# A change to a kernel

A Trainium2 kernel in Tile. Each change is traced through the code before it is run; then its result is given, and at the end why.

## The inputs

From the reference program:

~~~python
D_MODEL = 2048
BATCH = 1
SEQ = 256
DEPTH = 2
N_MIXERS = 4
HEAD_DIM = 128
GROUP_WIDTH = D_MODEL // N_MIXERS
MIX_WIDTH = N_MIXERS * GROUP_WIDTH
N_HEADS = GROUP_WIDTH // HEAD_DIM
Q_BLOCK = 128
ROPE_THETA = 10000.0
RMS_EPS = 1e-6
NEG_INF = -1e30
CMP_LEN = 32
CMP_STRIDE = 16
CMP_HIDDEN = HEAD_DIM
SEL_LEN = 64
SEL_TOPN = 16
WINDOW = 512
FORCED_BONUS = 1e6
MLA_Q_RANK = 384
MLA_KV_RANK = 128
MLA_NOPE = 128
MLA_ROPE = 64
MLA_V = 128
IN_WIDTH = sum(width for _, width in IN_SPLITS)
kernel_name = "hybrid_sb_nsa_fox_mla_layer"
_drawn_inputs = setup_inputs
def setup_inputs(seed: int = 0) -> dict:
    key = jax.random.key(seed)
    ks = jax.random.split(key, 17)
    f32 = jnp.float32
    def normal(k, shape, scale):
        return jax.random.normal(k, shape, f32) * scale
    def gain(k, shape):
        return 1.0 + 0.02 * jax.random.normal(k, shape, f32)
    flat = CMP_LEN * HEAD_DIM
    return {
        "x": normal(ks[0], (BATCH, SEQ, D_MODEL), 1.0),
        "pre_norm_g": gain(ks[1], (DEPTH, D_MODEL)),
        "post_norm_g": gain(ks[2], (DEPTH, D_MODEL)),
        "w_in": normal(ks[3], (DEPTH, D_MODEL, IN_WIDTH), D_MODEL ** -0.5),
        "b_in": normal(ks[4], (DEPTH, IN_WIDTH), 0.02),
        "w_out": normal(ks[5], (DEPTH, MIX_WIDTH, D_MODEL), MIX_WIDTH ** -0.5),
        "fox_forget_bias": jax.random.uniform(ks[6], (DEPTH, N_HEADS), f32, 1.0, 4.0),
        "nsa_cmp_pos_k": normal(ks[7], (DEPTH, CMP_LEN, HEAD_DIM), 0.02),
        "nsa_cmp_w1_k": normal(ks[8], (DEPTH, flat, CMP_HIDDEN), flat ** -0.5),
        "nsa_cmp_w2_k": normal(ks[9], (DEPTH, CMP_HIDDEN, HEAD_DIM), CMP_HIDDEN ** -0.5),
        "nsa_cmp_pos_v": normal(ks[10], (DEPTH, CMP_LEN, HEAD_DIM), 0.02),
        "nsa_cmp_w1_v": normal(ks[11], (DEPTH, flat, CMP_HIDDEN), flat ** -0.5),
        "nsa_cmp_w2_v": normal(ks[12], (DEPTH, CMP_HIDDEN, HEAD_DIM), CMP_HIDDEN ** -0.5),
        "mla_q_norm_g": gain(ks[13], (DEPTH, MLA_Q_RANK)),
        "mla_w_uq": normal(ks[14], (DEPTH, MLA_Q_RANK, N_HEADS * (MLA_NOPE + MLA_ROPE)), MLA_Q_RANK ** -0.5),
        "mla_kv_norm_g": gain(ks[15], (DEPTH, MLA_KV_RANK)),
        "mla_w_ukv": normal(ks[16], (DEPTH, MLA_KV_RANK, N_HEADS * (MLA_NOPE + MLA_V)), MLA_KV_RANK ** -0.5),
    }
def setup_inputs(seed=0):
    import zlib
    import numpy as np
    out = dict(_drawn_inputs(seed))
    spreads = {}
    factors = {'nsa_cmp_pos_k': 64.0, 'nsa_cmp_pos_v': 20.152, 'mla_q_norm_g': 8.0, 'mla_kv_norm_g': 8.0}
    for name, (base, spread) in spreads.items():
        noise = np.random.default_rng([zlib.crc32(name.encode()), seed]).standard_normal(out[name].shape)
        drawn = base * np.exp(spread * noise) if base else spread * noise
        out[name] = jnp.asarray(drawn.astype(out[name].dtype))
    for name, factor in factors.items():
        out[name] = (out[name] * factor).astype(out[name].dtype)
    return out
~~~

## The kernel

This version passes the check below. Parts that the changes do not touch are left out, as marked.

~~~python
from collections import deque
import numpy as np
import concourse.bass as bass
import concourse.bacc as bacc
import concourse.tile as tile
from concourse import mybir
from concourse.bass_utils import run_bass_kernel_spmd
F32 = mybir.dt.float32
F32R = mybir.dt.float32r
AF = mybir.ActivationFunctionType
OP = mybir.AluOpType
AX = mybir.AxisListType
# ... lines 13 to 15 left out
P = 128
L = 2
H = 4
NK = D // P
# ... lines 20 to 25 left out
NSA_Q, NSA_KC, NSA_KW, NSA_G = 2048, 2560, 3072, 3340
FOX_Q, FOX_K, FOX_V, FOX_F, FOX_G = 3852, 4364, 4876, 5388, 5392
MLA_C, MLA_KR, MLA_G = 5904, 6416, 6480
CST = {}
# ... lines 30 to 37 left out
NCST = _layout()
def _constants():
    f = np.float32
    c = np.zeros((P, NCST), f)
# ... lines 42 to 64 left out
    put("cadd", np.where(ok, 0.0, NEG).transpose(1, 0, 2))
    put("cmul", ok.astype(f).transpose(1, 0, 2))
    put("ntri", np.where(i[:, None] >= i[None, :], -1.0, 0.0))
    put("nones", -np.ones((P, P)))
    put("tri1", np.concatenate([(i[:, None] <= i[None, :]).astype(f), np.ones((P, P))], 1))
    put("rep", (i[:, None] % 32 == i[None, :] % 32).astype(f))
    sel = np.zeros((P, 4))
    for h in range(4):
        sel[h, h] = 1.0
        sel[32 + h, h] = 1.0
    put("sel", sel)
# ... lines 76 to 82 stand in the diff
MAJOR = 6
class Timed:
    def __init__(self, kr, eng, key, base, per):
        self.kr, self.eng, self.key, self.base, self.per = kr, eng, key, base, per
    def __getattr__(self, name):
        f = getattr(self.eng, name)
        if name == "dma_start":
            return f
        def call(out, *args, **kw):
            n = 1
            for d in out.shape[1:]:
                n *= d
            self.kr.count(self.key, self.base + self.per * n)
            return f(out, *args, **kw)
        return call
class Done:
    def __init__(self, kr):
        self.kr, self.t = kr, {}
    def add(self, key):
        self.t[key] = self.kr.dep + 100
    def at(self, key):
        return self.t.get(key, float("inf"))
class Queue:
    def __init__(self, kr, eng):
        self.kr, self.eng = kr, eng
        self.issued = self.moved = 0.0
    def dma_start(self, out, src):
        n = 4
        for d in out.shape:
# ... lines 112 to 118 stand in the diff
        self.vector = Timed(kr, nc.vector, "v", 75, 1.04)
        self.scalar = Timed(kr, nc.scalar, "s", 170, 0.75)
        self.gpsimd = Timed(kr, nc.gpsimd, "g", 150, 1.6)
        self.tensor, self.sync = nc.tensor, Queue(kr, nc.sync)
class Stream:
    RAW, BUFS = 3, 8
    def __init__(self, kr):
        self.kr = kr
        self.specs = []
        self.spare = 2
        self.side = deque()
        self.raw = {}
        self.parts = {}
        self.ready, self.came, self.end = {}, {}, {}
        self.loaded = self.his = self.los = self.used = self.freed = 0
    def add(self, srcs):
        self.specs.append(srcs)
    def load(self):
        kr = self.kr
        raw = kr.raw.tile([P, 2, 512], F32, name="raw")
        off = 0
        for s in self.specs[self.loaded]:
            n = s.shape[-1]
            if self.loaded:
                kr.nc.sync.dma_start(raw[:, :, off:off + n], s)
            else:
                for kk in range(2):
# ... lines 146 to 152 stand in the diff
    def loads(self):
        while self.loaded < len(self.specs) and self.loaded - self.los // 2 < self.RAW:
            self.load()
    def hi(self):
        kr = self.kr
        p, kk = divmod(self.his, 2)
        while self.loaded <= p:
            self.load()
        if kk == 0:
            hi = kr.whi.tile([P, 2, 512], F32R, name="whi")
            lo = kr.wlo.tile([P, 2, 512], F32R, name="wlo")
            self.parts[p] = (hi, lo)
        raw, w = self.raw[p]
        kr.now(self.came[p])
# ... lines 167 to 169 left out
    def lo(self):
        kr = self.kr
        p, kk = divmod(self.los, 2)
        raw, w = self.raw[p]
        hi, lo = self.parts[p]
        kr.now(self.ready.pop(self.los))
# ... lines 176 to 178 left out
        if kk == 1:
            del self.raw[p]
            self.loads()
    def tick(self, n=1):
        top = 2 * min(self.freed + self.BUFS - self.spare, len(self.specs))
        for _ in range(n):
# ... lines 185 to 189 left out
    def here(self):
        p = self.his // 2
        return p in self.came and self.came[p] <= max(self.kr.pt, self.kr.clk["s"]) + 200
# ... lines 193 to 198 left out
        self.kr.pt = max(self.kr.pt, self.end[2 * p], self.end[2 * p + 1] - 600)
        self.used += 1
        return self.parts[p]
    def free(self, n=1):
        for _ in range(n):
            del self.parts[self.freed]
            self.freed += 1
class Kernel:
    def __init__(self, nc, tc, a, pools):
# ... lines 208 to 214 left out
        self.done = Done(self)
        self.cols_of, self.ncols_of, self.ci = {}, {}, {}
        self.hcat, self.turn = {}, {}
    def pump(self, ns):
        self.pt += ns
        self.step()
        self.ws.tick()
    def now(self, at=0.0):
        self.dep = max(self.pt, at)
    def count(self, key, ns):
        self.clk[key] = max(self.clk[key], self.dep) + ns
        self.dep = self.clk[key] + 60
    def behind(self, key):
        return self.clk[key] - self.pt
    def step(self):
# ... lines 230 to 233 left out
        for i, task in enumerate(self.tasks):
            if task[0] <= self.pt and not (slow and not task[3]):
                self.now()
# ... lines 237 to 246 left out
    def spawn(self, gen, urgent=False):
        task = [self.pt, None, False, urgent]
        task[1] = gen(task)
        self.tasks.append(task)
# ... lines 251 to 254 left out
        task[2] = False
        self.free[tag] -= 1
    def give(self, tag):
        self.freed.append((self.dep + 100, tag))
    def until(self, task, key):
        while not self.done.at(key) <= self.pt:
            task[2] = True
            yield 0
        task[2] = False
    def finish(self, key=None):
        n = 0
        while self.tasks if key is None else not self.done.at(key) <= self.pt:
            if not self.step():
                self.ws.tick()
                self.pt += 100
            n += 1
            assert n < 5000, key
# ... lines 272 to 277 stand in the diff
        nc.vector.memset(self.ident, 1.0)
        nc.gpsimd.affine_select(self.ident, self.ident, pattern=[[1, P]], compare_op=OP.is_equal, fill=0.0,
                                base=0, channel_multiplier=-1)
        self.mhalf = self.one.tile([P, 2], F32, name="mhalf")
        nc.gpsimd.memset(self.mhalf, -0.5)
        self.cst = self.one.tile([P, NCST], F32, name="cst")
        self.fcb = self.one.tile([64, S], F32, name="fcb")
        nc.vector.memset(self.fcb, 1.0)
        self.fca = self.one.tile([64, S], F32, name="fca")
        nc.vector.memset(self.fca, 1.0)
        self.lfp = self.one.tile([P, 2, 64], F32, name="lfp")
        nc.vector.memset(self.lfp, 0.0)
    def c(self, name):
        a, b = CST[name]
        return self.cst[:, a:b]
# ... lines 293 to 309 left out
    def slot(self, name):
        return self.big.tile([P, 1024], F32, name=name, tag="big")
# ... lines 312 to 317 left out
    def rsqrt(self, out, ss, width, rest=None):
        nc = self.nc
        n = ss.shape[-1]
        nc.gpsimd.tensor_scalar(out, ss, 1.0 / width, EPS if rest is None else rest, op0=OP.mult, op1=OP.add)
        nc.gpsimd.tensor_tensor(out, out, self.mhalf[:, :n], op=OP.pow)
    def part_sums(self, ss):
# ... lines 324 to 327 left out
        nc.gpsimd.tensor_scalar(r, r, 1.0 / D, EPS, op0=OP.mult, op1=OP.add)
# ... lines 329 to 332 left out
    def sigmoid(self, e, x):
        nc = self.nc
        nc.scalar.activation(e, x, AF.Exp, scale=-1.0)
        nc.scalar.activation(e, e, AF.Ln, bias=1.0)
        nc.scalar.activation(e, e, AF.Exp, scale=-1.0)
    def gcols(self, l):
        nc = self.nc
        rows = self.zp.tile([NK, P], F32, name="grow", bufs=1)
        nc.sync.dma_start(rows, self.a["pre_norm_g"][l].rearrange("(k p) -> k p", p=P))
        def turn(task):
            yield 4000
            yield from self.take(task, "op")
            tp = self.bank("op")
            nc.tensor.transpose(tp[:, :NK], rows, self.ident[:NK, :NK])
# ... lines 347 to 350 left out
            self.done.add((l, "gcol"))
        self.spawn(turn)
    def part(self, x, i):
        return x[i // 2][:, (i % 2) * 512:(i % 2 + 1) * 512]
    def turning(self, l, t, xt, new=None, after=None, came=None):
        nc = self.nc
        def steps(task):
            if new is not None:
                yield from new[0]()
                new[1](0)
            yield 0
            for i in range(4):
                if new is not None and i < 3:
# ... lines 364 to 368 left out
                x = self.part(xt, i)
                if came is not None:
                    yield max(0, came[t, i] - self.pt)
                yield from self.take(task, "sp")
# ... lines 373 to 377 left out
                self.now()
                for k in range(4):
                    kk = i * 4 + k
                    h = self.hcat[kk // 2][:, kk % 2, :]
                    hl.append((h[:, t * P:(t + 1) * P], h[:, S + t * P:S + (t + 1) * P]))
                    nc.scalar.activation(hl[k][0], ps[:, k * P:(k + 1) * P], AF.Copy, scale=g[:, kk:kk + 1])
                for k in range(4):
                    kk = i * 4 + k
                    nc.vector.scalar_tensor_tensor(hl[k][1], ps[:, k * P:(k + 1) * P], g[:, kk:kk + 1],
                                                   hl[k][0].bitcast(F32), op0=OP.mult, op1=OP.subtract)
# ... lines 388 to 394 stand in the diff
        if after is not None:
            after()
        ss = self.sm.tile([P, 4], F32, name="ni_ss")
        for i in range(4):
            junk = self.t512("junk")
            nc.scalar.activation(junk, self.part(xt, i), AF.Square, accum_out=ss[:, i:i + 1])
            yield 0
        if t == 0:
            self.rc_next = self.zp.tile([P, 2], F32, name="rc", bufs=2)
            self.rr_next = self.zp.tile([P, S], F32, name="rr", bufs=2)
        r = self.rc_next[:, t:t + 1]
        self.rsqrt(r, ss[:, 3:4], D, self.part_sums(ss))
        yield 0
        rep = self.t256("rep")[:, :P]
        nc.vector.tensor_copy(rep, r.to_broadcast([P, P]))
        yield 0
        yield from self.take(task, "op")
        tp = self.bank("op")
        nc.tensor.transpose(tp[:, :P], rep, self.ident)
        self.pe(107)
        nc.vector.tensor_copy(self.rr_next[:, t * P:(t + 1) * P], tp[:, :P])
        self.give("op")
        self.done.add(("r", l, t))
    def w_in(self, l, cols):
        win = self.a["w_in"]
        for ks in range(NK // 2):
            self.ws.add([win[l, ks * 256:(ks + 1) * 256, c0:c0 + n].rearrange("(k p) c -> p k c", p=P)
                         for c0, n in cols])
    def w_out(self, l):
        wo = self.a["w_out"]
        for c in range(4):
            for g, hp in ORDER:
                r = (ROW0[g] + hp * 2) * P
                self.ws.add([wo[l, r:r + 2 * P, c * 512:(c + 1) * 512].rearrange("(k p) c -> p k c", p=P)])
    def all_weights(self):
        for l in range(L):
            for c in CHUNKS:
                self.w_in(l, c)
            self.w_out(l)
    def accs(self, n):
        r = []
        for _ in range(n):
            m = self.mm.tile([P, 512], F32, name="mm")
            r.append(m)
        return r
    def chunk(self, blocks, evac):
        acc = [self.accs(1 if b[0] == "T" else 2) for b in blocks]
        for ks in range(NK // 2):
            last = ks == NK // 2 - 1
            hi, lo = self.ws.get()
            for i, (b, row) in enumerate(zip(blocks, acc)):
                if b[0] == "T":
                    self.mm_t(row[0], hi, lo, b[1], ks)
                    if last:
                        evac(i, 0, row[0])
                else:
                    for t in range(2):
                        self.mm_k(row[t][:, :b[2]], self.h_at(ks, t), hi, lo, b[1], b[2], ks == 0, last)
                        if last:
                            evac(i, t, row[t])
            self.ws.free()
    def first_chunk(self, l, cols):
        w = sum(n for _, n in cols)
        major = MAJOR if l else 0
        acc = self.accs(2)
        dst = self.slot("kgrp").rearrange("p (t c) -> p t c", t=2)
        held = []
        def run(ks, t):
            self.finish(("h", l, t, ks // 2))
            self.mm_k(acc[t][:, :w], self.h_at(ks, t), *held[ks], 0, w, ks == 0, ks == NK // 2 - 1)
        for ks in range(NK // 2):
            if ks == major:
                for k in range(major):
                    run(k, 1)
                    self.ws.free()
            self.finish(("h", l, 0, ks // 2))
            held.append(self.ws.get())
            run(ks, 0)
            if ks >= major:
                run(ks, 1)
                self.ws.free()
        self.ws.spare = 2
        bias = self.k_bias(l, cols)
        def out(task):
            for t in range(2):
                yield from self.until(task, ("r", l, t))
# ... lines 481 to 483 left out
            self.done.add((l, "cq"))
        self.spawn(out, urgent=True)
        return dst
    def k_out(self, dst, acc, t, bias):
        self.now()
        self.nc.vector.scalar_tensor_tensor(dst, acc, self.rc[:, t:t + 1], bias, op0=OP.mult, op1=OP.add)
# ... lines 490 to 501 left out
    def mm_k(self, o, h, hi, lo, off, n, first, last):
        nc = self.nc
        for kk in range(2):
            hh, hl = h[0][:, kk, :], h[1][:, kk, :]
            nc.tensor.matmul(o, hh, hi[:, kk, off:off + n], start=(first and kk == 0), stop=False)
            nc.tensor.matmul(o, hh, lo[:, kk, off:off + n], start=False, stop=False)
            nc.tensor.matmul(o, hl, hi[:, kk, off:off + n], start=False, stop=(last and kk == 1))
            self.pump(n * 1.266)
    def evac_t(self, dst, acc):
        nc = self.nc
        self.now()
        t = self.t256("evt")
# ... lines 514 to 526 stand in the diff
                    nc.scalar.activation(d, d, AF.Identity, bias=self.cols[:, bias0 + i:bias0 + i + 1],
                                         scale=1.0 if scale is None else scale)
                self.done.add((l, bias0, i))
            self.spawn(rest, urgent=True)
        self.chunk([("T", i * P) for i in range(4)], evac)
        if gate is not None:
            def silu(task):
                for hp in range(2):
                    sl = slice(hp * 512, (hp + 1) * 512)
                    for hh in range(2):
                        yield from self.until(task, (l, bias0, hp * 2 + hh))
                    e = self.t512("sig")
                    for hh in range(2):
                        c = bias0 + hp * 2 + hh
                        nc.scalar.activation(e[:, hh * S:(hh + 1) * S], dst[:, hp * 512 + hh * S:hp * 512 + (hh + 1) * S],
                                             AF.Exp, bias=self.ncols[:, c:c + 1], scale=-1.0)
                    nc.scalar.activation(e, e, AF.Ln, bias=1.0)
                    nc.scalar.activation(e, e, AF.Exp, scale=-1.0)
                    yield 0
                    for hh in range(2):
                        c = bias0 + hp * 2 + hh
                        d = dst[:, hp * 512 + hh * S:hp * 512 + (hh + 1) * S]
                        nc.vector.scalar_tensor_tensor(d, d, self.cols[:, c:c + 1], e[:, hh * S:(hh + 1) * S],
                                                       op0=OP.add, op1=OP.mult)
                    self.gate[gate, hp] = dst[:, sl]
                    self.done.add((l, "gate", gate, hp))
            self.spawn(silu)
# ... lines 554 to 566 stand in the diff
    def rope(self, dst, x, co, si, n, d):
        nc = self.nc
        half = d // 2
        tmp = self.t512("ropet")
        tmp = tmp[:, :n * d].rearrange("p (n d) -> p n d", n=n)
        nc.gpsimd.tensor_mul(tmp[:, :, :half], x[:, :, half:],
                             si[:, None, :half].to_broadcast([P, n, half]))
        nc.gpsimd.tensor_mul(tmp[:, :, half:], x[:, :, :half],
                             si[:, None, half:].to_broadcast([P, n, half]))
        nc.vector.tensor_mul(dst, x, co[:, None, :].to_broadcast([P, n, d]))
        nc.vector.tensor_add(dst, dst, tmp)
    def attend(self, pairs, scale, o, v0, v1, start, stop, gate=None):
# ... lines 579 to 581 left out
        for a, q0, s1 in ((0, 0, 128), (128, 128, 256)):
            for i, (q, k) in enumerate(pairs):
# ... lines 584 to 591 left out
        for i, (a, b) in enumerate(((0, 128), (128, 384))):
            nc.vector.tensor_tensor_reduce(z[:, a:b], sp[:, a:b], m[:, a:b], 1.0, NEG, OP.add, OP.max,
                                           mx[:, i:i + 1])
        nc.vector.tensor_scalar(nm, mx, -scale, None, op0=OP.mult)
        yield 0
        for i, (a, b) in enumerate(((0, 128), (128, 384))):
            nc.scalar.activation(z[:, a:b], z[:, a:b], AF.Exp, bias=nm[:, i:i + 1], scale=scale,
# ... lines 599 to 601 left out
        if gate is not None:
            nc.vector.tensor_mul(su, su, gate)
        for i, (a, b) in enumerate(((0, 128), (128, 384))):
# ... lines 605 to 619 left out
    def mix(self, l, g, hp, o):
        nc = self.nc
        m = self.t512("mixt")
        nc.vector.tensor_mul(m, o, self.gate[g, hp])
# ... lines 624 to 628 left out
        self.done.add((l, "mix", g, hp))
    def lanes(self, l, g, head, need=()):
        for hp in range(2):
            def lane(task, hp=hp):
                for key in need:
                    yield from self.until(task, key)
                yield from self.take(task, "op")
                yield from self.take(task, "sp")
                o = self.bank("op")
                for hh in range(2):
                    yield from head(hp * 2 + hh, o[:, hh * S:(hh + 1) * S])
                self.give("sp")
                yield from self.until(task, (l, "gate", g, hp))
                self.mix(l, g, hp, o)
                self.give("op")
            self.spawn(lane)
    def vectors(self, l):
        nc, a = self.nc, self.a
        rows = self.zp.tile([P, P], F32, name="rows", bufs=1)
        nc.gpsimd.memset(rows, 0.0)
        b = a["b_in"][l]
        lay = [("sbqk", b[0:2048]), ("cmp", b[NSA_KC:NSA_KC + 256]), ("nsag", b[NSA_G:NSA_G + 1536]),
# ... lines 651 to 672 stand in the diff
            self.cols_of[l] = self.zp.tile([P, P], F32, name="cols", bufs=2)
            nc.vector.tensor_copy(self.cols_of[l], tp[:, :P])
            nc.vector.tensor_scalar(self.cols_of[l][:, 124:128], self.cols_of[l][:, 0:4], SCALE, None, op0=OP.mult)
            self.ncols_of[l] = self.zp.tile([P, P], F32, name="ncols", bufs=2)
            nc.vector.tensor_scalar(self.ncols_of[l], self.cols_of[l], -1.0, None, op0=OP.mult)
            self.give("op")
            self.done.add((l, "cols"))
        self.spawn(turn)
    def mla(self, l, cq):
# ... lines 682 to 694 stand in the diff
            g = self.cols[:, self.ci["qng"]:self.ci["qng"] + 4]
            cT = self.slot("cT")
            cT = cT.rearrange("p (k c) -> p k c", k=4)
            for t in range(2):
                ss = self.sm.tile([P, 2], F32, name="ml_ss")
                r = self.sm.tile([P, 2], F32, name="ml_r")
                junk = self.t512("junk")
                for i, (a, b) in enumerate(((0, 384), (384, 512))):
                    nc.scalar.activation(junk[:, a:b], cq[:, t, a:b], AF.Square, scale=(b - a) ** -0.5,
                                         accum_out=ss[:, i:i + 1])
                self.rsqrt(r, ss, 1.0)
                for i, (a, b) in enumerate(((0, 384), (384, 512))):
                    nc.vector.tensor_scalar(cq[:, t, a:b], cq[:, t, a:b], r[:, i:i + 1], None, op0=OP.mult)
            yield 0
            for t in range(2):
                yield from self.take(task, "sp")
                tp = self.bank("sp")
                for k in range(4):
                    nc.tensor.transpose(tp[:, k * P:(k + 1) * P], cq[:, t, k * P:(k + 1) * P], self.ident)
                self.pe(430)
                for k in range(4):
                    nc.scalar.activation(cT[:, k, t * P:(t + 1) * P], tp[:, k * P:(k + 1) * P], AF.Copy,
                                         scale=g[:, k:k + 1])
                self.give("sp")
                yield 0
            yield 0
            m["qn"] = qn = self.slot("qn")
            m["kn"] = kn = self.slot("kn")
            v = self.slot("mv")
# ... lines 724 to 729 stand in the diff
                for k in range(3):
                    nc.tensor.matmul(o[:, :256], cT[:, k, t * P:(t + 1) * P],
                                     wuq[k].rearrange("p (h c) -> p h c", h=4)[:, :, 128:192],
                                     start=(k == 0), stop=(k == 2))
                self.pe(1300)
                nc.vector.tensor_copy(qr[:, t, :], o[:, :256])
                yield 0
                self.rope_q(t, qr[:, t, :])
            for hp in range(2):
                for hh in range(2):
# ... lines 740 to 742 left out
                    for k in range(3):
                        nc.tensor.matmul(o[:, hh * S:(hh + 1) * S], wuq[k][:, h * 192:h * 192 + 128],
# ... lines 745 to 752 left out
                for hh in range(2):
                    h = hp * 2 + hh
                    nc.tensor.matmul(o[:, hh * S:(hh + 1) * S], wukv[:, h * 256:h * 256 + 128], cT[:, 3, :],
# ... lines 756 to 759 left out
            for t in range(2):
                o = self.bank("op")
                nc.tensor.matmul(o, cT[:, 3, t * P:(t + 1) * P],
                                 wukv.rearrange("p (h c) -> p h c", h=4)[:, :, 128:256], start=True, stop=True)
# ... lines 764 to 767 left out
            self.done.add((l, "mla"))
        self.spawn(pre)
# ... lines 770 to 772 left out
                                (m["qrT"][r0:r0 + 64, hp, :], m["krT"][r0:r0 + 64, :])], SCALE_MLA, o,
                               m["v"][:, 0, h * P:(h + 1) * P], m["v"][:, 1, h * P:(h + 1) * P], True, True)
        self.mla_head = head
    def rope_q(self, t, qr):
        q3 = self.t256("q3")
        self.rope(q3.rearrange("p (h d) -> p h d", h=4), qr.rearrange("p (h d) -> p h d", h=4),
                  self.c3("cosr", 2)[:, t, :], self.c3("sinr", 2)[:, t, :], 4, 64)
        self.m["q3", t] = q3
    def mla_rope(self, l, nb):
        nc = self.nc
# ... lines 783 to 788 stand in the diff
                self.rope(kr[:, 0:1, :], nb[:, t, 268:332][:, None, :], self.c3("cosr", 2)[:, t, :],
                          self.c3("sinr", 2)[:, t, :], 1, 64)
                nc.vector.tensor_copy(kr[:, 1, :], kr[:, 0, :])
                krs.append(kr)
            yield from self.until(task, (l, "mla"))
            rT = self.big.tile([P, 4, S], F32, name="rT", tag="big")
            m["qrT"], m["krT"] = rT[:, 0:2, :], rT[:, 2, :]
            for t in range(2):
                yield from self.take(task, "sp")
                tp = self.bank("sp")
# ... lines 799 to 807 left out
            self.done.add((l, "mla_rope"))
        self.spawn(rope)
    def nsa_kv(self, l):
        nc = self.nc
        b = self.bcast(self.a["b_in"][l, NSA_KC + 256:NSA_KC + 512])
        ci = self.ci["cmp"]
# ... lines 814 to 816 left out
        def evac(i, t, acc):
            if i < 2:
                u = self.evac_t(tTs[i], acc)
                nc.vector.tensor_mul(tTs[i], u, self.rr)
                nc.scalar.activation(tTs[i], tTs[i], AF.Identity, bias=self.cols[:, ci + i:ci + i + 1])
# ... lines 822 to 825 left out
        def blocks(task):
            yield from self.until(task, (l, "mla"))
            for i, pos in enumerate(("posk", "posv")):
                blk = self.big.tile([P, 32, 32], F32, name="blk", tag="big")
                nc.vector.memset(blk[:, :, 15:], 0.0)
                pc = self.cols[:, self.ci[pos]:self.ci[pos] + 32]
                src = bass.AP(tensor=tTs[i].tensor, offset=tTs[i].offset, ap=[tTs[i].ap[0], [1, 32], [16, 15]])
                nc.vector.tensor_add(blk[:, :, :15], src, pc[:, :, None].to_broadcast([P, 32, 15]))
                blks.append(blk)
                yield 0
        self.spawn(blocks)
        def compress(task):
            yield from self.until(task, (l, "mla"))
            for i, (w1, w2) in enumerate((("nsa_cmp_w1_k", "nsa_cmp_w2_k"), ("nsa_cmp_w1_v", "nsa_cmp_w2_v"))):
                yield from self.take(task, "op")
# ... lines 841 to 856 stand in the diff
                                         start=(q == 0 and j < 4), stop=(q == 3 and j >= 4),
                                         tile_position=(0, g), skip_group_check=True)
# ... lines 859 to 866 stand in the diff
                h2 = self.bank("op")
                nc.tensor.matmul(h2[:, :P], hs, self.c("rep"), start=True, stop=True)
                self.pe(220)
                hx = self.t256("hx")[:, :P]
                self.sigmoid(hx, h2[:, :P])
                nc.vector.tensor_mul(hx, hx, h2[:, :P])
                yield 0
                o = self.bank("op")
                nc.tensor.matmul(o[:, :P], hx, w2t, start=True, stop=True)
                self.pe(220)
# ... lines 877 to 892 left out
            self.done.add((l, "cmp"))
        self.spawn(compress)
    def nsa_q(self, l):
        nc = self.nc
        q = self.k_group(l, [(NSA_Q, 512)])
        self.nqT = self.slot("nqT")
        q4 = self.nqT.rearrange("p (h c) -> p h c", h=4)
        def turn(task):
            qs = []
            for t in range(2):
# ... lines 903 to 905 left out
                qs.append(qq)
                yield 0
                yield from self.take(task, "sp")
# ... lines 909 to 916 left out
            self.done.add((l, "nsa_q"))
        self.spawn(turn)
    def nsa_keys(self, l, nb):
        nc = self.nc
        br = self.sm.tile([P, 2, 12], F32, name="br")
        nc.scalar.activation(br, nb[:, :, 256:268], AF.Exp, scale=-1.0)
        nc.vector.tensor_scalar(br, br, 1.0, None, op0=OP.add)
# ... lines 924 to 926 left out
        def turn(task):
            for t in range(2):
# ... lines 929 to 931 left out
                self.rope(kk[:, 1:2, :], nb[:, t, :P][:, None, :], co, si, 1, P)
                yield 0
                yield from self.take(task, "sp")
# ... lines 935 to 941 left out
            self.done.add((l, "nsa_k"))
        self.spawn(turn)
    def nsa_cmp(self, l):
        nc = self.nc
        def probs(task):
            for key in ("cmp", "nsa_q"):
                yield from self.until(task, (l, key))
            yield from self.take(task, "sp")
# ... lines 950 to 965 left out
            nc.scalar.activation(pc, pc, AF.Exp, scale=SCALE)
            su = self.sm.tile([P, 8], F32, name="csu")
            nc.vector.tensor_reduce(su, pc, axis=AX.X, op=OP.add)
# ... lines 969 to 984 left out
            self.done.add((l, "nsa_c"))
        self.spawn(probs)
    def nsa_head(self, nb):
        def head(h, o):
# ... lines 989 to 992 left out
            yield from self.attend([(q, self.nkT[:, 0, :])], SCALE, o, self.sel[:, 0, P:], self.sel[:, 1, P:],
                                   False, False, self.br[:, :, h, 1])
            yield from self.attend([(q, self.nkT[:, 1, :])], SCALE, o, nb[:, 0, 128:256], nb[:, 1, 128:256],
                                   False, True, self.br[:, :, h, 2])
        return head
    def fox_cum(self, l, nb):
# ... lines 999 to 1001 left out
        nc.vector.tensor_add(f, nb[:, :, 332:336], fb[:, None, :4].to_broadcast([P, 2, 4]))
        e = self.sm.tile([P, 2, 4], F32, name="fe")
        nc.scalar.activation(e, f, AF.Abs)
        nc.scalar.activation(e, e, AF.Exp, scale=-1.0)
# ... lines 1006 to 1010 left out
        def cum(task):
            yield 0
            yield from self.take(task, "op")
# ... lines 1014 to 1023 left out
            self.done.add((l, "cum"))
        self.spawn(cum)
    def fox_head(self, q, k, v):
        def head(h, o):
            fa = self.t256("fa")[:64, :]
            a, _ = CST["sel"]
            self.nc.vector.tensor_scalar(fa, self.fca, self.cst[0:64, a + h:a + h + 1], None, op0=OP.mult)
            yield 0
            yield from self.attend([(q[:, h * S:(h + 1) * S], k[:, h * S:(h + 1) * S]), (fa, self.fcb)], SCALE,
                                   o, v[:, 0, h * P:(h + 1) * P], v[:, 1, h * P:(h + 1) * P], True, True)
        return head
    def sb_head(self, q, k, v):
# ... lines 1036 to 1040 left out
        def head(h, o):
# ... lines 1042 to 1049 left out
            nc.scalar.activation(e, e, AF.Exp, scale=-1.0)
            nc.scalar.activation(e, e, AF.Ln, bias=1.0)
            nc.vector.scalar_tensor_tensor(e, zp[:, :384], 0.0, e, op0=OP.max, op1=OP.add)
# ... lines 1053 to 1068 left out
    def load_x(self, src, t):
        xs = []
        for i in range(2):
            x = self.slot("x")
# ... lines 1073 to 1075 left out
            xs.append(x)
        return xs
    def out_proj(self, l, xsrc, dst):
# ... lines 1079 to 1083 left out
        def run(acc, i, w, toks):
            g, hp = ORDER[i]
            self.finish((l, "mix", g, hp))
            for t in toks:
                sl = (slice(None), slice(hp * 2, hp * 2 + 2), slice(t * P, (t + 1) * P))
                self.mm_k(acc[t], (self.mxh[g][sl], self.mxl[g][sl]), *w, 0, 512, i == 0, i == 7)
        def evac(acc, c, t, g):
            if c % 2 == 0:
                ys[t][c // 2] = self.slot("y")
# ... lines 1093 to 1097 left out
        def post(t, xs):
# ... lines 1099 to 1103 left out
            def new(c):
                y = self.part(ys[t], c)
                nc.vector.scalar_tensor_tensor(y, y, self.po_r, self.part(xs, c), op0=OP.mult, op1=OP.add)
            def store(c):
                nc.sync.dma_start(dst[t * P:(t + 1) * P, c * 512:(c + 1) * 512], self.part(ys[t], c))
            if l + 1 < L:
                self.turning(l + 1, t, ys[t], (start, new), lambda: [store(c) for c in range(4)])
            else:
                for _ in start():
# ... lines 1113 to 1116 left out
        for c in range(4):
            g = self.bcast(self.a["post_norm_g"][l, c * 512:(c + 1) * 512])
            acc = self.accs(2)
            if c == 2:
                xs = [self.load_x(xsrc, t) for t in range(2)]
            first = 8 if c < 3 else 8 - major
            for i in range(first):
                run(acc, i, self.ws.get(), (0, 1))
                self.ws.free()
# ... lines 1126 to 1128 left out
        held = {}
        self.ws.spare = 1
        for i in range(first, 8):
            held[i] = self.ws.get()
            run(acc, i, held[i], (0,))
        evac(acc, 3, 0, g)
        post(0, xs[0])
        for i in range(first, 8):
            run(acc, i, held[i], (1,))
            self.ws.free()
        evac(acc, 3, 1, g)
        post(1, xs[1])
    def layer(self, l, xsrc, dst):
        self.mxh, self.mxl, self.gate = {}, {}, {}
# ... lines 1143 to 1156 stand in the diff
        self.nsa_cmp(l)
        self.lanes(l, "nsa", self.nsa_head(nb), [(l, "nsa_k"), (l, "nsa_c")])
        self.t_group(l, ci["nsag"], gate="nsa")
        q, qd = self.t_group(l, 124, scale=SCALE)
        k, kd = self.t_group(l, ci["sbqk"] + 4)
        v = self.k_group(l, [(SB_V, 512)])
        self.lanes(l, "sb", self.sb_head(q, k, v), qd + kd)
        self.t_group(l, ci["sbg"], gate="sb")
        q, qd = self.t_group(l, ci["foxqk"])
        k, kd = self.t_group(l, ci["foxqk"] + 4)
        v = self.k_group(l, [(FOX_V, 512)])
        self.lanes(l, "fox", self.fox_head(q, k, v), [(l, "cum")] + qd + kd)
        self.t_group(l, ci["foxg"], gate="fox")
        self.out_proj(l, xsrc, dst)
        if l + 1 == L:
            self.finish()
_NAMES = ("x", "pre_norm_g", "post_norm_g", "w_in", "b_in", "w_out", "fox_forget_bias",
          "nsa_cmp_pos_k", "nsa_cmp_w1_k", "nsa_cmp_w2_k", "nsa_cmp_pos_v", "nsa_cmp_w1_v", "nsa_cmp_w2_v",
          "mla_q_norm_g", "mla_w_uq", "mla_kv_norm_g", "mla_w_ukv")
def body(nc, tc, a, out):
    pools = {}
    from contextlib import ExitStack
    with ExitStack() as st:
        for name, bufs in (("one", 1), ("raw", Stream.RAW), ("whi", Stream.BUFS), ("wlo", Stream.BUFS), ("big", 20), ("bc", 3),
                           ("zp", 2), ("sm", 2)):
            pools[name] = st.enter_context(tc.tile_pool(name=name, bufs=bufs))
        pools["mm"] = st.enter_context(tc.tile_pool(name="mm", bufs=4, space=PSUM))
        psb = st.enter_context(tc.tile_pool(name="ps", bufs=1, space=PSUM))
        pools["ps"] = psb
        nc.scalar.preload_act_table_set("natural_log_exp_and_others")
        kr = Kernel(nc, tc, a, pools)
        kr.ws = Stream(kr)
        st.enter_context(tc.manual_schedule())
        kr.all_weights()
        kr.consts()
        x0 = a["x"][0]
        dr = st.enter_context(tc.tile_pool(name="dram", bufs=1, space=bass.MemoryType.DRAM))
        x1 = dr.tile([S, D], F32, name="x1")
# ... lines 1195 to 1216 stand in the diff
        kr.layer(1, x1, out)
def kernel(x, pre_norm_g, post_norm_g, w_in, b_in, w_out, fox_forget_bias,
           nsa_cmp_pos_k, nsa_cmp_w1_k, nsa_cmp_w2_k, nsa_cmp_pos_v, nsa_cmp_w1_v, nsa_cmp_w2_v,
           mla_q_norm_g, mla_w_uq, mla_kv_norm_g, mla_w_ukv):
    given = (x, pre_norm_g, post_norm_g, w_in, b_in, w_out, fox_forget_bias,
             nsa_cmp_pos_k, nsa_cmp_w1_k, nsa_cmp_w2_k, nsa_cmp_pos_v, nsa_cmp_w1_v, nsa_cmp_w2_v,
             mla_q_norm_g, mla_w_uq, mla_kv_norm_g, mla_w_ukv)
    arrays = {n: np.ascontiguousarray(v) for n, v in zip(_NAMES, given)}
    arrays["cst"] = _constants()
    nc = bacc.Bacc("TRN2", target_bir_lowering=False, num_devices=1)
    a = {n: nc.dram_tensor(n, v.shape, mybir.dt.from_np(v.dtype), kind="ExternalInput").ap()
# ... lines 1228 to 1233 left out
~~~

## The check

Each version is built for the chip and then run in the instruction-level simulator with its race detector on. The run must end, and the outputs must be finite and agree with the reference within bounds. A version can fail by a data race, a semaphore race, a deadlock, NaN or inf, wrong values, a read of memory that it has not written, or a refusal by the build. The simulator fills memory that was never written with NaN and refuses most reads of bytes that still belong to an earlier tile. Tile gives a tile its slot at its first write; tiles of one tag take their slots in the order in which the code first writes them, while other ready work may be reordered; a deadlock over slots is found when the kernel is built.

## Change 1, to the kernel above

~~~diff
--- before.py
+++ after.py
@@ -76,7 +76,7 @@
     return c
 ORDER = [("mla", 0), ("mla", 1), ("nsa", 0), ("nsa", 1), ("sb", 0), ("sb", 1), ("fox", 0), ("fox", 1)]
 ROW0 = {"sb": 0, "nsa": 4, "fox": 8, "mla": 12}
-CHUNKS = [[(MLA_C, 512)], [(NSA_KW, 268), (MLA_KR, 64), (FOX_F, 4)], [(MLA_G, 512)], [(NSA_KC, 512)],
+CHUNKS = [[(MLA_C, 512)], [(MLA_G, 512)], [(NSA_KW, 268), (MLA_KR, 64), (FOX_F, 4)], [(NSA_KC, 512)],
           [(NSA_Q, 512)], [(NSA_G, 512)], [(SB_Q, 512)], [(SB_K, 512)], [(SB_V, 512)], [(SB_G, 512)],
           [(FOX_Q, 512)], [(FOX_K, 512)], [(FOX_V, 512)], [(FOX_G, 512)]]
 LAG = 1500
@@ -112,7 +112,7 @@
             n *= d
         self.issued = max(self.issued + 460, self.kr.dep)
         self.moved = max(self.moved, self.issued + 700) + n / 355
-        self.kr.came = self.moved + 900
+        self.came = self.moved + 900
         self.eng.dma_start(out, src)
 class Engines:
     def __init__(self, kr, nc):
@@ -146,7 +146,7 @@
                     kr.nc.sync.dma_start(raw[:, kk, off:off + n], s[:, kk, :])
             off += n
         self.raw[self.loaded] = (raw, off)
-        self.came[self.loaded] = kr.came
+        self.came[self.loaded] = kr.nc.sync.came
         self.loaded += 1
         if self.side and self.loaded > 5:
             self.side.popleft()()
@@ -272,6 +272,14 @@
     def pe(self, ns):
         self.pt += ns
         self.dep = max(self.dep, self.pt)
+    def later(self, loads, key):
+        def run(f, last):
+            self.now()
+            f()
+            if last:
+                self.done.t[key] = self.nc.sync.came
+        for i, f in enumerate(loads):
+            self.ws.side.append(lambda f=f, last=(i == len(loads) - 1): run(f, last))
     def consts(self):
         nc = self.nc
         self.ident = self.one.tile([P, P], F32, name="ident")
@@ -388,7 +396,7 @@
                 self.give("sp")
                 self.done.add(("h", l, t, i))
                 yield 0
-            self.spawn(lambda task: self.factor(task, l, t, xt, after))
+            self.spawn(lambda task: self.factor(task, l, t, xt, after), urgent=True)
         self.spawn(steps, urgent=True)
     def factor(self, task, l, t, xt, after):
         nc = self.nc
@@ -514,13 +522,15 @@
         nc.scalar.activation(t, acc[:, S:], AF.Copy)
         nc.vector.tensor_add(t, acc[:, :S], t)
         return t
-    def t_group(self, l, bias0, scale=None, gate=None):
+    def t_group(self, l, bias0, scale=None, gate=None, need=()):
         nc = self.nc
         dst = self.slot("tgrp")
         def evac(i, _, acc):
             d = dst[:, i * S:(i + 1) * S]
             u = self.evac_t(d, acc)
             def rest(task):
+                for key in need:
+                    yield from self.until(task, key)
                 nc.vector.tensor_mul(d, u, self.rr)
                 if gate is None:
                     yield 0
@@ -554,13 +564,11 @@
         return dst, [(l, bias0, i) for i in range(4)]
     def k_bias(self, l, cols):
         return self.bcast([self.a["b_in"][l, c0:c0 + n] for c0, n in cols])
-    def k_group(self, l, cols, need=None):
+    def k_group(self, l, cols):
         w = sum(n for _, n in cols)
         b = self.k_bias(l, cols)
         dst = self.slot("kgrp").rearrange("p (t c) -> p t c", t=2)
         def evac(i, t, acc):
-            if need is not None:
-                self.finish(need)
             self.k_out(dst[:, t, :w], acc[:, :w], t, b[:, :w])
         self.chunk([("K", 0, w)], evac)
         return dst
@@ -651,22 +659,22 @@
                ("foxg", b[FOX_G:FOX_G + 512]), ("mlag", b[MLA_G:MLA_G + 512]),
                ("qng", a["mla_q_norm_g"][l]), ("kvng", a["mla_kv_norm_g"][l])]
         r = 0
+        loads = []
         for name, v in lay:
             n = v.shape[-1] // P
-            self.ws.side.append(lambda r=r, n=n, v=v: nc.sync.dma_start(rows[r:r + n, :], v.rearrange("(r c) -> r c", c=P)))
+            loads.append(lambda r=r, n=n, v=v: nc.sync.dma_start(rows[r:r + n, :], v.rearrange("(r c) -> r c", c=P)))
             self.ci[name] = r
             r += n
         for name, v in (("posk", a["nsa_cmp_pos_k"][l]), ("posv", a["nsa_cmp_pos_v"][l])):
-            self.ws.side.append(lambda r=r, v=v: nc.sync.dma_start(rows[r:r + 32, :], v))
+            loads.append(lambda r=r, v=v: nc.sync.dma_start(rows[r:r + 32, :], v))
             self.ci[name] = r
             r += 32
         ci = self.ci
         ci["sbg"], ci["foxqk"] = ci["sbqk"] + 12, ci["nsag"] + 4
         assert r <= 124
-        self.ws.side.append(lambda: self.done.add((l, "rows")))
+        self.later(loads, (l, "rows"))
         def turn(task):
             yield from self.until(task, (l, "rows"))
-            yield 5000
             yield from self.take(task, "op")
             tp = self.bank("op")
             nc.tensor.transpose(tp[:, :P], rows, self.ident)
@@ -682,13 +690,10 @@
         nc = self.nc
         m = self.m = {}
         def pre(task):
-            wuq = []
-            for k in range(3):
-                w = self.slot("wuq")
-                nc.sync.dma_start(w[:, :768], self.a["mla_w_uq"][l, k * P:(k + 1) * P, :])
-                wuq.append(w[:, :768])
+            wuq = [self.slot("wuq")[:, :768] for _ in range(3)]
             wukv = self.slot("wukv")
-            nc.sync.dma_start(wukv, self.a["mla_w_ukv"][l])
+            self.later([lambda k=k: nc.sync.dma_start(wuq[k], self.a["mla_w_uq"][l, k * P:(k + 1) * P, :])
+                        for k in range(3)] + [lambda: nc.sync.dma_start(wukv, self.a["mla_w_ukv"][l])], (l, "wuq"))
             yield from self.until(task, (l, "cq"))
             yield from self.until(task, (l, "cols"))
             self.cols, self.ncols = self.cols_of[l], self.ncols_of[l]
@@ -724,6 +729,7 @@
             m["v"] = v = v.rearrange("p (t c) -> p t c", t=2)
             qr = self.slot("qr")
             qr = qr[:, :512].rearrange("p (t c) -> p t c", t=2)
+            yield from self.until(task, (l, "wuq"))
             yield from self.take(task, "op")
             for t in range(2):
                 o = self.bank("op")
@@ -783,6 +789,7 @@
         m = self.m
         def rope(task):
             krs = []
+            yield from self.until(task, "cst")
             for t in range(2):
                 kr = self.t256("kr")
                 kr = kr[:, :128].rearrange("p (h d) -> p h d", h=2)
@@ -841,16 +848,19 @@
                 hp = self.bank("op")
                 w2t = self.zp.tile([P, P], F32, name="w2t")
                 nc.sync.dma_start(w2t, self.a[w2][l])
-                ws = []
+                ws = [self.slot("w1") for _ in range(2)]
                 def w1_load(q):
-                    w = self.slot("w1")
-                    nc.sync.dma_start(w.rearrange("p (j c) -> p j c", j=8),
-                                      self.a[w1][l, q * 1024:(q + 1) * 1024, :].rearrange("(j p) c -> p j c", p=P))
-                    ws.append(w)
+                    if q > 1:
+                        ws.append(self.slot("w1"))
+                    w = ws[q]
+                    self.later([lambda: nc.sync.dma_start(
+                        w.rearrange("p (j c) -> p j c", j=8),
+                        self.a[w1][l, q * 1024:(q + 1) * 1024, :].rearrange("(j p) c -> p j c", p=P))],
+                        (l, "w1", i, q))
                 w1_load(0)
                 w1_load(1)
-                yield 8000
                 for q in range(4):
+                    yield from self.until(task, (l, "w1", i, q))
                     for j in range(8):
                         g = 32 * (j % 4)
                         nc.tensor.matmul(hp[g:g + 32, :P], blks[i][:, q * 8 + j, :], ws[q][:, j * P:(j + 1) * P],
@@ -859,8 +869,6 @@
                     self.pe(600)
                     if q + 2 < 4:
                         w1_load(q + 2)
-                    if q < 3:
-                        yield 5000
                 hs = self.t256("hs")[:, :P]
                 nc.vector.tensor_copy(hs, hp[:, :P])
                 yield 0
@@ -1143,14 +1151,15 @@
         cq = self.first_chunk(l, CHUNKS[0])
         ci = self.ci
         self.mla(l, cq)
-        nb = self.k_group(l, CHUNKS[1], (l, "cq"))
+        self.finish((l, "cq"))
+        self.t_group(l, ci["mlag"], gate="mla", need=[(l, "cols")])
+        nb = self.k_group(l, CHUNKS[2])
         self.mla_rope(l, nb)
         self.fox_cum(l, nb)
         self.lanes(l, "mla", self.mla_head, [(l, "mla"), (l, "mla_rope")])
         if l + 1 < L:
             self.gcols(l + 1)
             self.vectors(l + 1)
-        self.t_group(l, ci["mlag"], gate="mla")
         self.nsa_kv(l)
         self.nsa_keys(l, nb)
         self.nsa_q(l)
@@ -1195,22 +1204,24 @@
         kr.gcols(0)
         xs = [[kr.slot("x") for _ in range(2)] for _ in range(2)]
         came = {}
-        def load(c):
-            for t in range(2):
-                kr.now()
-                kr.nc.sync.dma_start(kr.part(xs[t], c), x0[t * P:(t + 1) * P, c * 512:(c + 1) * 512])
-                came[t, c] = kr.came
-        for c in range(4):
-            if c < 3:
-                kr.ws.load()
-            load(c)
+        def load(c, t):
+            kr.now()
+            kr.nc.sync.dma_start(kr.part(xs[t], c), x0[t * P:(t + 1) * P, c * 512:(c + 1) * 512])
+            came[t, c] = kr.nc.sync.came
+        load(0, 0)
+        kr.ws.load()
+        load(0, 1)
+        kr.ws.load()
+        for t in range(2):
+            load(1, t)
+        kr.ws.load()
+        for c in range(2, 4):
+            for t in range(2):
+                load(c, t)
         kr.finish((0, "gcol"))
         kr.vectors(0)
-        for i in range(0, NCST, 512):
-            def part(i=i, j=min(i + 512, NCST)):
-                kr.now()
-                kr.nc.sync.dma_start(kr.cst[:, i:j], a["cst"][:, i:j])
-            kr.ws.side.append(part)
+        kr.later([lambda i=i, j=min(i + 512, NCST): kr.nc.sync.dma_start(kr.cst[:, i:j], a["cst"][:, i:j])
+                  for i in range(0, NCST, 512)], "cst")
         for t in range(2):
             kr.turning(0, t, xs[t], came=came)
         kr.layer(0, x0, x1)
~~~

### Trace

1. The diff, hunk by hunk.
 - `CHUNKS`: MLA_G becomes entry 1 and the 336-column entry becomes entry 2.
 - `Queue.came` replaces `kr.came`, and `Stream.load` reads it.
 - `later` is new: closures go on `ws.side`, and the last one sets `done.t[key]`.
 - `factor` is spawned urgent (tag "op", tiles `rc`, `rr`).
 - `t_group` gets `need`, waited for inside `rest`.
 - `k_group` loses `need`.
 - `vectors` uses `later`, and `yield 5000` is gone.
 - `mla.pre`: the wuq and wukv loads (pool `big`) are deferred, with a wait on "wuq".
 - `mla_rope` waits for "cst".
 - `compress`: the w1 loads are deferred and each trip waits for its key.
 - `layer`: `finish((l,"cq"))`, then the mlag group, then `k_group(CHUNKS[2])`.
 - `body`: the x and weight loads are interleaved differently, and cst goes through `later`.

2. Weight stream against consumers. `all_weights` adds specs in `CHUNKS` order: MLA_C, MLA_G, NSA_KW+MLA_KR+FOX_F, NSA_KC, and so on. `layer` consumes `first_chunk(CHUNKS[0])`, then `t_group(ci["mlag"])` (4 T blocks, 512 columns), then `k_group(l, CHUNKS[2])` of width 268+64+4=336, then `nsa_kv`. Pairs 0-7, 8-15, 16-23 and 24-31 match. The `nb` offsets 268:332 and 332:336 follow the unchanged column list.

3. `came`. Is it read before it exists? `Stream.load` and `load(c, t)` both read it after a `dma_start` in the same function, and `run` reads it after `f()`. `came[t, i]` is set for all eight pairs: (0,0), (0,1), (1,0), (1,1), and c=2,3. No printed line still reads `kr.came`. Lines 1073 to 1075 and the body of `bcast` are left out.

4. The side queue. It is popped once per load when `self.loaded > 5`, first in first out. The entries of `vectors` are sbqk, cmp, nsag, foxg, mlag, qng, kvng, posk and posv: 9. Rows are 16+2+12+4+4+3+1=42, plus 64 gives 106, within `assert r <= 124`. They go out with loads 6 to 14. The cst parts (ceil(NCST/512), call it N) take loads 15 to 14+N, and the four wuq/wukv entries follow, since `pre` can append only after `mla` is called.

5. Is the constant table read before its DMA is emitted? `rope_q` in `pre` reads `cosr` after `until(task, (l, "wuq"))`, and that entry is behind cst in the same deque. `mla_rope` waits for "cst" itself. The mla lanes need "mla_rope", so masks are covered. `fox_cum` shows no wait, but it is called after 24 pairs were consumed, so at least 24 loads have happened, with room for 19 pops: 9+N fits for N up to 10. NCST is computed in lines left out; printed entries such as ntri 128, nones 128, tri1 256, rep 128 and sel 4 are small. The new order puts one more chunk before this call than the old one did.

6. Late-bound closures. The wuq lambda binds `k=k`. In `w1_load`, `w` and `q` are locals of that call. `w1` and `i` belong to the loop of `compress`; the key with `i` is built at once. `self.a[w1]` is evaluated when popped, yet the loop cannot leave i=0 before `until(task, (l, "w1", i, q))` passed for q=0..3, so all four lambdas ran. List indices: `ws` starts with 2 tiles, q=2 appends the third, q=3 the fourth; `ws[q]` exists at each trip.

7. Reads of w1 and wuq before a write. The key is set only in the `run` of the last load, after `f()`, so each matmul is emitted after its DMA and Tile adds the semaphore. The wuq key goes with the wukv load, fourth and last. `pre` waits before `take(task, "op")`, so no bank is held meanwhile. `compress` holds "op" while it waits, as it held it during the removed yields; stream loads do not need "op".

8. Can a `finish` starve the side queue? `finish` advances `ws.tick`, capped by `top`. `finish((l,"cq"))` needs only `out`, which needs ("r", l, t) from `factor`; neither uses a side entry. `finish((l,"mix",g,hp))` comes in `out_proj`, after 14 chunks (112 loads) against 9+N+4+9+8 entries in layer 0 and 12 in layer 1. The final `finish()` is covered by the same count.

9. PSUM "mm", 4 buffers. The T group takes four while `first_chunk` had two. Is a slot waited for whose reader comes later in the code? `finish((l, "cq"))` stands before `t_group`, and `done.add((l, "cq"))` follows the `k_out` evacuations. Both old accumulators have their last reader emitted before the third new first write. The removed `finish(need)` in `evac` guarded `self.rc`, and the earlier finish covers that too.

10. `need=[(l, "cols")]` in `rest`. `u` from `t256("evt")` stays live until `rest` is emitted. If cols came late, four `evt` tiles would be open and a fifth writer or a small buffer count could block the build. Timing in layer 0: the last row load is load 14, and `loads` runs up to BUFS-spare+RAW = 9 pairs ahead of `freed`, so it can go out near freed=5. A 512 KiB pair costs about 1.5 us in `Queue` against 4*648 ns = 2.6 us of pump, so loading keeps ahead. Rows are in by about the end of the first chunk; the transpose then has the MLA_G chunk of roughly 20 us before the first `evac`. In layer 1, cols was made during layer 0. The suspicion closes on the code's own clock.

11. `self.cols` during the gate. With `gate` set, `rest` does only `tensor_mul(d, u, self.rr)`; `self.rr` is needed after cq is done. `silu` reads `self.ncols` and `self.cols`, assigned in `pre` after cq and cols. Could `silu` of layer 1 see layer 0's columns? Both tasks are non-urgent; `pre` is spawned before `t_group`, its two conditions are already true at the start of the chunk in layer 1, and `step` scans `self.tasks` from the front. `silu` is spawned only after the chunk. In layer 0, `rest` waits for cols, and `silu` waits for the `done` of `rest`, at least 100 later. `pre` goes first.

12. Urgent `factor`. `rc_next` is created when t==0. The t=0 steps are spawned first and their parts come first (`load(0,0)`, then `load(0,1)`), so factor 0 sits ahead of factor 1 with equal yields. "op" is free again after the gcol turn and row turn, each of which gives it back.

13. `rows` has one buffer. `vectors(1)` memsets it after 24 pairs of layer 0; the transpose of layer 0 ran around the second chunk, so its release is already emitted. The `cols` and `ncols` tiles have two buffers.

14. Pool `big`, 20 slots. The mlag gate lives one chunk longer, while wuq and w1 take slots later, at their DMAs. Compress waits now cost about one pair (2.6 us) per load instead of 8000 and 5000, so its tiles are freed no later. The exact peak depends on left-out lines (`hcat`, `mxh`), so no total is formed. The w1 DMA on the sync queue is the place where a full pool would hurt; nothing printed shows it filling.

15. Weighing. No printed line gives a fault. The riskiest new access is `silu` and `rest` of the moved mlag group against `self.cols` and the open `evt` tiles, closed by `need=[(l, "cols")]` with `pre` earlier in the task list. Next is the deferred w1 load, closed by its per-q `until`. Residual risk lies in slot pressure and unseen lines of `step`. The forecast is a pass.

Verdict before the run: it passes the check (chance of passing: 82 in 100).

### Result

The version passed the check.

## Why change 1 passed

A near version deadlocked:

~~~text
DeadlockException: Deadlock detected!
Tile mm_472 (needed by I-493, InstMatmult from kernel.py::505) is waiting for a slot of tag 'mm' (without tag= or offset=, a tile's tag is its name) of pool 'mm' (bufs=4); all of that tag's slots are held by mm_130, mm_131, mm_470, mm_471.
Tile raw_501 (needed by I-502, InstDMACopy from kernel.py::116) is waiting for a slot of tag 'raw' (without tag= or offset=, a tile's tag is its name) of pool 'raw' (bufs=3); all of that tag's slots are held by raw_414, raw_439, raw_464.
If the tiles on a line above must be live at the same time, raise bufs= for their tag or give some of them another tag.
  line 1240, in kernel: with tile.TileContext(nc) as tc:
~~~

From that version to this one:

~~~diff
--- before.py
+++ after.py
@@ -397,5 +397,5 @@
                 self.done.add(("h", l, t, i))
                 yield 0
-            self.spawn(lambda task: self.factor(task, l, t, xt, after))
+            self.spawn(lambda task: self.factor(task, l, t, xt, after), urgent=True)
         self.spawn(steps, urgent=True)
     def factor(self, task, l, t, xt, after):
@@ -1152,5 +1152,6 @@
         ci = self.ci
         self.mla(l, cq)
-        self.t_group(l, ci["mlag"], gate="mla", need=[(l, "cq"), (l, "cols")])
+        self.finish((l, "cq"))
+        self.t_group(l, ci["mlag"], gate="mla", need=[(l, "cols")])
         nb = self.k_group(l, CHUNKS[2])
         self.mla_rope(l, nb)
~~~

The easiest place to break was tag `mm` of pool `mm`, with four slots. `first_chunk` leaves two accumulators unread until `out` has waited for `("r", l, t)` and emitted `k_out`. The moved mlag `t_group` then takes four more through `accs(1)` per T block, so six tiles want four slots. `self.finish((l, "cq"))` stands before it. It steps the tasks until `out` has done `self.done.add((l, "cq"))`, so the readers of both old accumulators are emitted before the third new first write.

The near version had only `need=[(l, "cq"), (l, "cols")]`. That holds back `rest`, which `evac` spawns only after the last matmul of its block, and not the matmuls themselves. Its message fits: `mm_472` waits while `mm_130` and `mm_131` (likely the `first_chunk` pair) and `mm_470`, `mm_471` (the first two T blocks) hold all four. Likely `k_out` stood behind work of `factor`, whose `nc.tensor.transpose` came after the blocked matmul on TensorE. The `raw` line is likely a consequence, since the stalled matmuls stop the weight stream.

`urgent=True` on `factor` likely brings `("r", l, t)` sooner; its effect alone was not run. The deciding rule, slots held until released with `bufs=4`, comes from the message and the code.

On a chip. No chip run of this version is shown, and a pass in the simulator leaves that open.

The trace in hindsight. The forecast was right. Step 9 decided it: two old plus four new accumulators against four slots, closed by `finish((l, "cq"))`, down to "the third new first write", which is the tile the near version could not place. The counts hold on recount: 42+64=106 rows, room for 19 pops after 24 loads, 112 loads in 14 chunks. Step 12 treats the urgent `factor` only as an ordering risk, not as help for `cq`. Step 5 rests on the unseen NCST, steps 10 to 13 on the modelled clock and left-out lines of `step`, and step 14 on a guess that compress tiles are freed no later, without weighing side entries already queued ahead of w1. The pass settles the doubts about slots and `evt` tiles for this build.

To carry over. When a chunk that takes more PSUM accumulators is moved directly behind one whose evacuation is a deferred task, count the tiles of the tag against `bufs` and check that the old accumulators' readers are emitted before the first write that lacks a slot. A wait placed in the new chunk's own evacuation comes too late for that.
